# A change to a kernel

A Trainium2 kernel in raw Bass. Each change is traced through the code before it is run; then its result is given, and at the end why.

## The inputs

From the reference program:

~~~python
D_MODEL = 1024
BATCH = 1
SEQ = 1024
DEPTH = 1
DEC_BATCH = 8
DEC_SEQ = 4
PAST_LEN = 1024
PAGE_SIZE = 128
A_HEADS = 8
A_HEAD_DIM = 64
A_ROT_DIM = A_HEAD_DIM // 4
A_PATTERNS = ((128, 1), (512, 4), (2048, 16))
A_MAX_WINDOW = 2048
A_WIDTH = A_HEADS * A_HEAD_DIM
B_HEADS = 8
B_NOPE_DIM = 64
B_ROPE_DIM = 32
B_V_DIM = 64
B_Q_LORA = 384
B_KV_LORA = 256
D_FF = 4 * D_MODEL
PLE_DIM = 256
ROPE_THETA = 500000.0
RMS_EPS = 1e-6
Q_BLOCK = 128
IN_SPLITS = (A_WIDTH, A_WIDTH, A_WIDTH, B_Q_LORA, B_KV_LORA, B_ROPE_DIM, D_MODEL, D_MODEL)
D_IN = sum(IN_SPLITS)
kernel_name = 'hybrid_dilated_mla_decoder_step'
_drawn_inputs = setup_inputs
def setup_inputs(seed: int = 0) -> dict:
    key = jax.random.key(seed)
    ks = jax.random.split(key, 26)
    n_pages = PAST_LEN // PAGE_SIZE
    n_used = DEC_BATCH * n_pages
    n_phys = (5 * n_used + 3) // 4
    wb = min(A_MAX_WINDOW, PAST_LEN)
    f32 = jnp.float32
    def nrm(k, shape, scale=1.0):
        return jax.random.normal(k, shape, f32) * scale
    def gain(k, shape):
        return 1.0 + 0.05 * jax.random.normal(k, shape, f32)
    page_table = jax.random.permutation(ks[6], n_phys)[:n_used].reshape(DEC_BATCH, n_pages).astype(jnp.int32)
    return {
        'x_prompt': nrm(ks[0], (BATCH, SEQ, D_MODEL)),
        'x_sample': nrm(ks[1], (DEC_BATCH, DEC_SEQ, D_MODEL)),
        'cache_win_k': nrm(ks[2], (DEPTH, DEC_BATCH, wb, A_HEADS, A_HEAD_DIM)),
        'cache_win_v': nrm(ks[3], (DEPTH, DEC_BATCH, wb, A_HEADS, A_HEAD_DIM)),
        'cache_ckv': nrm(ks[4], (DEPTH, n_phys, PAGE_SIZE, B_KV_LORA)),
        'cache_kpe': nrm(ks[5], (DEPTH, n_phys, PAGE_SIZE, B_ROPE_DIM)),
        'page_table': page_table,
        'p_prompt': nrm(ks[7], (DEPTH, BATCH, SEQ, PLE_DIM)),
        'p_sample': nrm(ks[8], (DEPTH, DEC_BATCH, DEC_SEQ, PLE_DIM)),
        'g_mix': gain(ks[9], (DEPTH, D_MODEL)),
        'w_in': nrm(ks[10], (DEPTH, D_MODEL, D_IN), D_MODEL ** -0.5),
        'g_q': gain(ks[11], (DEPTH, B_Q_LORA)),
        'w_uq': nrm(ks[12], (DEPTH, B_Q_LORA, B_HEADS * (B_NOPE_DIM + B_ROPE_DIM)), B_Q_LORA ** -0.5),
        'g_kv': gain(ks[13], (DEPTH, B_KV_LORA)),
        'w_uk': nrm(ks[14], (DEPTH, B_KV_LORA, B_HEADS, B_NOPE_DIM), B_KV_LORA ** -0.5),
        'w_uv': nrm(ks[15], (DEPTH, B_KV_LORA, B_HEADS, B_V_DIM), B_KV_LORA ** -0.5),
        'w_oa': nrm(ks[16], (DEPTH, A_WIDTH, D_MODEL), A_WIDTH ** -0.5),
        'w_ob': nrm(ks[17], (DEPTH, B_HEADS * B_V_DIM, D_MODEL), (B_HEADS * B_V_DIM) ** -0.5),
        'w_o': nrm(ks[18], (DEPTH, D_MODEL, D_MODEL), D_MODEL ** -0.5),
        'g_ffn': gain(ks[19], (DEPTH, D_MODEL)),
        'w_up': nrm(ks[20], (DEPTH, D_MODEL, D_FF), D_MODEL ** -0.5),
        'w_down': nrm(ks[21], (DEPTH, D_FF, D_MODEL), D_FF ** -0.5),
        'g_ple': gain(ks[22], (DEPTH, D_MODEL)),
        'w_ple_gate': nrm(ks[23], (DEPTH, D_MODEL, D_MODEL), D_MODEL ** -0.5),
        'w_ple': nrm(ks[24], (DEPTH, PLE_DIM, D_MODEL), PLE_DIM ** -0.5),
        'g_final': gain(ks[25], (D_MODEL,)),
    }
def setup_inputs(seed=0):
    import zlib
    import numpy as np
    out = dict(_drawn_inputs(seed))
    spreads = {}
    factors = {'cache_kpe': 3.624, 'g_q': 8.0, 'g_ple': 22.136}
    for name, (base, spread) in spreads.items():
        noise = np.random.default_rng([zlib.crc32(name.encode()), seed]).standard_normal(out[name].shape)
        drawn = base * np.exp(spread * noise) if base else spread * noise
        out[name] = __import__('jax').numpy.asarray(drawn.astype(out[name].dtype))
    for name, factor in factors.items():
        out[name] = (out[name] * factor).astype(out[name].dtype)
    return out
~~~

## The kernel

This version passes the check below. Parts that the changes do not touch are left out, as marked.

~~~python
from contextlib import ExitStack
import numpy as np
import concourse.bass as bass
from concourse import mybir
F32 = mybir.dt.float32
F32R = mybir.dt.float32r
I32 = mybir.dt.int32
ALU = mybir.AluOpType
ACT = mybir.ActivationFunctionType
P = 128
D = 1024
SEQ = 1024
NSEQ, TDEC = 8, 4
NS = NSEQ * TDEC
T = SEQ + NS
NT = SEQ // P + 1
ROWS = [P] * (NT - 1) + [NS]
NCH = 3
CH = T // NCH
KD = D // P
H = 8
E = 64
# ... lines 23 to 28 left out
PAST, PAGE = 1024, 128
# ... lines 30 to 34 left out
FLOOR = -3e38
# ... lines 36 to 38 left out
BYTES = 4
BASE = 16512
R1 = BASE + 7168
R2 = R1 + 2 * KD * T * BYTES
# ... lines 43 to 47 left out
class Room:
    def __init__(self, nc, start, end=TOP):
        self.nc, self.next, self.end = nc, start, end
    def __call__(self, name, shape, dt=F32):
        size = -(-int(np.prod(shape[1:])) * BYTES // 32) * 32
        assert self.next + size <= self.end, (name, self.next + size, self.end)
        made = self.nc.alloc_sbuf_tensor_at(name, list(shape), dt, offset=self.next)
        self.next += size
        return made
# ... lines 57 to 90 left out
        self.mask_w_c = io["mask_w_c"]
# ... lines 92 to 104 left out
def build(nc, io):
    with ExitStack() as ctx:
        g = Program(nc, io)
        g.stage_sems = []
        def sem(name):
            g.stage_sems.append(nc.alloc_semaphore(name=name))
            return g.stage_sems[-1]
        g.sem = sem
        g.bank = ctx.enter_context(nc.psum_tensor("bank", [P, 8, 512], F32))
# ... lines 114 to 119 left out
        g.v_d = dram("v_d", (T, H * E))
        room = Room(nc, BASE, R1)
        g.ident = room("ident", [P, P])
# ... lines 123 to 135 left out
        room = Room(nc, R1, R2)
        g.h_hi = room("h_hi", [P, KD, T], F32R)
        g.h_lo = room("h_lo", [P, KD, T], F32R)
        room = Room(nc, R_CQ)
        g.cq = room("cq", [P, NT, QL])
        g.ckv_at = room.next
        g.ckv = room("ckv", [P, NT, KL + RD])
        room = Room(nc, R2)
        g.qb_t = room("qb_t", [BH, H, T])
        g.kb_t = room("kb_t", [BH, H, SEQ])
        g.vb = room("vb", [P, NT - 1, H * E])
        g.room_kept = room.next
        g.w_uv_sb = room("w_uv_sb", [P, 2, H * E])
        g.ckv_t = room("ckv_t", [P, 2, T])
        g.kpe_t = room("kpe_t", [RD, NS])
        g.ql_t = room("ql_t", [P, 2, NSEQ, H, TDEC])
        g.qpe_t = room("qpe_t", [RD, NSEQ, H, TDEC])
        g.room_b = room.next
        room = Room(nc, g.room_b, R_CQ)
        g.w_uq_sb = room("w_uq_sb", [P, 3, H * BH])
        g.w_uk_sb = room("w_uk_sb", [P, 2, H * E])
        g.cos_b_sb = room("cos_b_sb", [P, NT, 16])
        g.sin_b_sb = room("sin_b_sb", [P, NT, 16])
        g.g_q_sb = room("g_q_sb", [P, 3])
        g.l_in = g.sem("l_in")
        project_natural(g)
        project_gates(g)
        room = Room(nc, R1, R2)
        g.o_hi = room("o_hi", [P, KD, T], F32R)
        g.o_lo = room("o_lo", [P, KD, T], F32R)
        g.latent_mask = Room(nc, Ahead.start_of("latent") - SEQ * BYTES)("latent_mask", [P, NT - 1, P])
        project_latents(g)
        renew_semaphores(g)
        g.win_nat = Room(nc, g.room_b)("win_nat", [P, 3, NT - 1, H * E // 2])
        g.wqk_in = [g.sem(f"wqk_in{m}") for m in range(4)]
        g.wt_full = g.sem("wt_full")
# ... lines 172 to 178 stand in the diff
        nc.clear_and_free_semaphores(g.stage_sems)
def renew_semaphores(g):
    g.nc.clear_and_free_semaphores(g.stage_sems)
    g.stage_sems.clear()
    g.nc.all_engine_barrier()
def inverse_root(pool, g, out, total, scale, scaled, at, done):
    pool.tensor_scalar(out, total, scale, EPS, ALU.mult, ALU.add).then_inc(scaled, 1)
    pool.wait_ge(scaled, at)
    half = g.nhalf[:out.shape[0], :].to_broadcast(list(out.shape))
    pool.tensor_tensor(out, out, half, ALU.pow).then_inc(done, 1)
def project_natural(g):
    nc = g.nc
    room = Room(nc, R2, R_CQ)
    g.gate_stage_at = room.next
    w_st = room("wn_st", [P, KD, 512])
    g.gate_split_at = room.next + KD * 512 * BYTES
    w_hi = room("wn_hi", [P, 2, KD, 512], F32R)
    w_lo = room("wn_lo", [P, 2, KD, 512], F32R)
    early = Room(nc, room.next)
    nat = early("nat", [P, 3, 512])
    room_after_nat = early.next
    x_nat = room("x_nat", [P, 3, D])
    x_nat_end = room.next
    x_t = room("x_t", [P, 2, KD, P])
    hg = room("hg", [P, 2, KD // 2, P])
    p_nat = room("p_nat", [P, 2, PLE])
    p_t = room("p_t", [P, 2, 2, P])
    diag = room("diag", [P, 2, P])
# ... lines 207 to 212 left out
    square = Room(nc, g.ckv_at)("square", [P, D])
    room = Room(nc, room_after_nat, x_nat_end)
# ... lines 215 to 221 left out
    squared, scaled, rooted, normed, turned, l_step, lat_out, lat_tabs, l_set = map(g.sem, (
        "l_squared", "l_scaled", "l_rooted", "l_normed", "l_turned", "l_step", "l_out", "l_tabs", "l_set"))
    (consts, x_squared, tr, t_copied, hg_ready, hi_done, lo_done, stat_ready, rstd_ready, diag_ready, bc_full,
     bc_got, gain_in, gain_t, set_up, got_gain, p_full, p_got, rstd8_set) = map(g.sem, (
         "consts", "x_squared", "tr", "t_copied", "hg_ready", "hi_done", "lo_done", "stat_ready", "rstd_ready",
         "diag_ready", "bc_full", "bc_got", "gain_in", "gain_t", "set_up", "got_gain", "p_full", "p_got", "rstd8_set"))
    x_in = [g.sem(f"x_in{j}") for j in range(3)]
    x_out = [g.sem(f"x_out{j}") for j in range(2)]
    p_in = [g.sem(f"p_in{j}") for j in range(2)]
    p_out = [g.sem(f"p_out{j}") for j in range(2)]
    wn_in, wn_hi, wn_lo, n_full, n_got, roped, tabs, ra_s = map(
        g.sem, ("wn_in", "wn_hi", "wn_lo", "n_full", "n_got", "roped", "tabs", "ra_s"))
    nat_out = [g.sem(f"nat_out{j}") for j in range(3)]
    g.w_stage = Room(nc, g.gate_stage_at)("w_stage_gates", [P, 2, KD, P])
    split_room(g, Room(nc, g.gate_split_at), "gates")
    gates = g.w_in[0].rearrange("(k p) c -> p k c", p=P)
    dest = {2: (g.q_d, None), 3: (g.k_d, g.win_k_prompt), 4: (g.v_d, g.win_v_prompt)}
    steps = [(b, t) for b in range(5) for t in range(NT)]
    stored = [s for s in steps if s[0] >= 2]
    def written(m, place):
        return 16 * sum(1 if stored[n][0] == 2 else 2 for n in range(place, m, 3))
    def low_block(eng, b):
        n = BLK_COLS[b][1]
        eng.tensor_tensor(w_lo[:, b % 2, :, :n], w_st[:, :, :n], w_hi[:, b % 2, :, :n].bitcast(F32),
                          ALU.subtract).then_inc(wn_lo, 1)
    with nc.Block() as block:
        @block.sync
        def _(sp):
            def load_x(t):
# ... lines 251 to 253 left out
                src = g.x_prompt[0, t * P:(t + 1) * P, :] if t < NT - 1 else g.x_sample.rearrange("n t d -> (n t) d")
                sp.dma_start(x_nat[:ROWS[t], t % 3, :], src).then_inc(x_in[t % 3], 16)
            def load_p(t):
                if t >= 2:
                    sp.wait_ge(p_full, t - 1)
                src = g.p_prompt[0, 0, t * P:(t + 1) * P, :] if t < NT - 1 else g.p_sample[0].rearrange("s t c -> (s t) c")
                sp.dma_start(p_nat[:ROWS[t], t % 2, :], src).then_inc(p_in[t % 2], 16)
# ... lines 261 to 266 left out
            sp.dma_start(g.ident[:, :], g.ident_c).then_inc(consts, 16)
# ... lines 268 to 273 left out
            for tab, src in ((cos_a, g.cos_a_c), (sin_a, g.sin_a_c)):
                sp.dma_start(tab[:, :, :], src).then_inc(tabs, 16)
# ... lines 276 to 287 left out
            for tab, src in ((cos_b, g.cos_b_c), (sin_b, g.sin_b_c)):
                sp.dma_start(tab[:, :, :], src).then_inc(lat_tabs, 16)
# ... lines 290 to 303 left out
            for t in range(NT):
                r = ROWS[t]
                sp.wait_ge(normed, t + 1)
                sp.wait_ge(turned, t + 1)
# ... lines 308 to 315 left out
        def _(pool):
            for n in range(2 * NT):
# ... lines 318 to 320 left out
                pool.tensor_tensor(g.h_lo[where], hg[:, n % 2, :, :ROWS[t]], g.h_hi[where].bitcast(F32),
                                   ALU.subtract).then_inc(lo_done, 1)
# ... lines 323 to 337 left out
        def _(pe):
            def turn_x(t):
                pe.wait_ge(x_in[t % 3], 16 * (t // 3 + 1))
                for half in range(2):
# ... lines 342 to 344 left out
                    for k in range(4):
                        at = (4 * half + k) * P
# ... lines 347 to 395 left out
        def _(act):
# ... lines 397 to 402 left out
            def take(s):
# ... lines 404 to 436 left out
            for t in range(NT):
# ... lines 438 to 440 left out
                act.activation(square[:ROWS[t], :], x_nat[:ROWS[t], t % 3, :], ACT.Square,
                               accum_out=stat[:ROWS[t], t:t + 1]).then_inc(x_squared, 1)
# ... lines 443 to 451 left out
            for s in range(NT - 4, 5 * NT):
# ... lines 453 to 460 left out
                if 2 * NT <= s < 3 * NT:
                    t = s - 2 * NT
                    for which, (x, w) in enumerate(((g.cq, QL), (g.ckv, KL))):
                        if t or which:
                            act.wait_ge(squared, 2 * t + which)
                        act.activation(lat_square[:ROWS[t], :w], x[:ROWS[t], t, :w], ACT.Square,
                                       accum_out=lat_stat[:ROWS[t], which, t:t + 1]).then_inc(squared, 1)
# ... lines 468 to 470 left out
        def _(dve):
# ... lines 472 to 496 left out
            for t in range(NT):
# ... lines 498 to 501 left out
                if t % 3 == 2:
                    dve.wait_ge(bc_full, t + 1)
                    at, w = (t - 2) * P, 2 * P + r
# ... lines 505 to 552 left out
        last = pe.matmul(out, v, a, start=False, stop=n == len(ks) - 1)
# ... lines 554 to 569 left out
def project_gates(g):
    nc = g.nc
    room = Room(nc, g.gate_split_at + KD * 512 * BYTES, g.room_kept)
# ... lines 573 to 580 left out
    with nc.Block() as block:
        @block.sync
        def _(sp):
            def pair(i):
                for j in range(2):
                    sp.wait_ge(g.w_split, i * 2 + U + j - 1)
                    sp.dma_start(g.w_stage[:, j], gates[:, :, bass.ds(i * 256 + GATE_COL + j * P, P)]).then_inc(g.w_loaded[j], 16)
                copy_cache(sp, g, g.cache_win_k, g.win_k_sample, i, 1)
            copy_cache(sp, g, g.cache_win_k, g.win_k_sample, 0, 1)
            load_latent_weights(g, sp)
            with sp.Fori(1, n // 2) as i:
                pair(i)
        @block.gpsimd
        def _(pool):
            def pair(i):
                for j in range(2):
                    pool.wait_ge(g.w_loaded[j], i * 16 + 16)
                    pool.wait_ge(g.full, i * 6 + C + 3 * j - 3)
                    split_weights(pool, g, j, i * 2 + U + j + 1)
            with pool.Fori(1, n // 2) as i:
                pair(i)
        @block.tensor
        def _(pe):
            def pair(i):
                for j in range(2):
                    pe.wait_ge(g.w_split, i * 2 + U + j + 1)
                    for c in range(NCH):
                        if not first(i):
                            pe.wait_ge(g.free, i * 6 + C + 3 * j + c - 5)
                        multiply_chunk(pe, g, 3 * j + c, j, c, [(k, k) for k in range(KD)], g.h_hi, g.h_lo)
            in_pairs(pe, n, pair)
        @block.vector
        def _(dve):
            def pair(i):
                for q in range(6):
                    c = q % 3
                    dve.wait_ge(g.full, i * 6 + C + q + 1)
                    if not (first(i) and q < 2):
                        dve.wait_ge(gate_ready, i * 6 + q - 1)
                    dve.tensor_tensor(scaled[:, q % 2, :], g.bank[:, q, :CH], g.rstd_bc[:, c * CH:(c + 1) * CH],
                                      ALU.mult).then_inc(g.free, 1)
            in_pairs(dve, n, pair)
        @block.scalar
        def _(act):
            def pair(i):
# ... lines 626 to 647 left out
def project_latents(g):
    nc = g.nc
    room = Room(nc, R1, R2)
# ... lines 651 to 662 left out
    with nc.Block() as block:
        @block.sync
        def _(sp):
            sp.wait_ge(cq_full, NT)
            sp.wait_ge(ck_full, NT)
            sp.dma_start(g.latent_mask[:, :, :], g.mask_b_c).then_inc(mask_in, 16)
            sp.wait_ge(mask_in, 16)
        @block.tensor
        def _(pe):
# ... lines 672 to 744 left out
            for c in range(2):
                for h in range(H):
                    at = (c * H + h) * NS
# ... lines 748 to 750 left out
        def _(act):
# ... lines 752 to 758 left out
            for t in range(NT):
                r = ROWS[t]
                for half in range(2):
# ... lines 762 to 765 left out
                    act.activation(q_nat[:r, t % 2, half * QL:(half + 1) * QL], g.bank[:r, n % 4, :QL], ACT.Copy,
                                   scale=root_q[:r, t:t + 1]).then_inc(qg, 1)
# ... lines 768 to 774 left out
        def _(dve):
# ... lines 776 to 812 left out
def attend_prompt(g, kind, ahead):
    nc = g.nc
    window = kind == "window"
    room = Room(nc, R2, ahead.start) if window else Room(nc, g.room_b, ahead.start - SEQ * BYTES)
    sem = lambda name: g.sem(f"{kind[0]}_{name}")
    if window:
        q_t = room("qw_t", [P, H // 2, SEQ])
        k_t = room("kw_t", [P, H // 2, SEQ])
        v = room("vw", [P, NT - 1, H * E])
        head = lambda x, h: x[E * (h % 2):E * (h % 2) + E, h // 2, :]
    else:
        q_t, k_t, v = g.qb_t, g.kb_t, g.vb
        head = lambda x, h: x[:, h, :]
    mask = room(f"{kind}_mask", [P, NT - 1, P]) if window else g.latent_mask
    prob = room(f"{kind}_prob", [P, 4, SEQ])
    prob_t = room(f"{kind}_prob_t", [P, 2, NT - 1, P])
    top = room(f"{kind}_top", [P, 4, 4])
    mask_in, v_in, s_full, s_got, e_done, inv_done, p_ready, t_full, t_got, o_full, o_hi_s, o_got = map(sem, (
        "mask_in", "v_in", "s_full", "s_got", "e_done", "inv_done", "p_ready", "t_full", "t_got", "o_full", "o_hi", "o_got"))
    steps = [(h, i) for h in range(H) for i in reversed(range(NT - 1))]
# ... lines 833 to 840 left out
    N = len(steps)
    with nc.Block() as block:
        @block.sync
        def _(sp):
            if window:
                sp.dma_start(mask[:, :, :], g.mask_w_c).then_inc(mask_in, 16)
                load_queries_and_keys(g, sp, (3,))
                sp.dma_start(v[:, :, :], g.v_d[:SEQ, :].rearrange("(t p) c -> p t c", p=P)).then_inc(v_in, 16)
                sp.wait_ge(g.wt_full, 16)
            ahead.load(g, sp)
            if not window:
                for s in range(NSEQ):
                    sp.wait_ge(o_got, s * (N // NSEQ) + 1)
                    copy_cache(sp, g, g.cache_win_v, g.win_v_sample, s, 1)
        @block.gpsimd
        def _(pool):
            if not window:
                ahead.load_rotary(g, pool)
        @block.tensor
        def _(pe):
            def scores(s):
                h, i = steps[s]
                if s >= 2:
                    pe.wait_ge(s_got, s - 1)
                for at in range(0, (i + 1) * P, 512):
                    w = min(512, (i + 1) * P - at)
                    last = pe.matmul(g.bank[:, 2 * (s % 2) + at // 512, :w], head(q_t, h)[:, i * P:(i + 1) * P],
                                     head(k_t, h)[:, at:at + w], start=True, stop=True)
                last.then_inc(s_full, 1)
            def transposes(s):
                pe.wait_ge(p_ready, s + 1)
                for n, a, b in groups[s]:
                    if n >= 2:
                        pe.wait_ge(t_got, n - 1)
                    for j in range(a, b):
                        last = pe.transpose(g.bank[:, 4 + n % 2, (j - a) * P:(j - a + 1) * P],
                                            prob[:, s % 4, j * P:(j + 1) * P], g.ident[:, :])
                    last.then_inc(t_full, 1)
            def values(s):
                h, i = steps[s]
                if window and s == 0:
                    pe.wait_ge(v_in, 16)
                if s >= 2:
                    pe.wait_ge(o_got, s - 1)
                lo = E * (h % 2)
                for n, a, b in groups[s]:
                    pe.wait_ge(t_got, n + 1)
                    for j in range(a, b):
                        last = pe.matmul(g.bank[lo:lo + E, 6 + s % 2, :P], v[:, j, h * E:(h + 1) * E],
                                         prob_t[:, s % 2, j, :], start=j == 0, stop=j == i)
                last.then_inc(o_full, 1)
            if window:
                turn_window(pe, g)
                for odd in range(2):
                    pe.wait_ge(g.wt_got[odd], 8)
            for s in range(3):
                scores(s)
            for s in range(N):
                if s + 3 < N:
                    scores(s + 3)
                transposes(s)
                if s >= 1:
                    values(s - 1)
            values(N - 1)
        @block.vector
        def _(dve):
            def largest(s):
                h, i = steps[s]
                w = (i + 1) * P
                dve.wait_ge(s_full, s + 1)
                if s >= 4:
                    dve.wait_ge(t_full, groups[s - 4][-1][0] + 1)
                dve.tensor_tensor_reduce(out=prob[:, s % 4, :w],
                                         in0=g.bank[:, 2 * (s % 2):2 * (s % 2) + 2, :].rearrange("p a b -> p (a b)")[:, :w],
                                         in1=mask[:, NT - 2 - i:, :].rearrange("p a b -> p (a b)"),
                                         scale=-1.0, scalar=-FLOOR, op0=ALU.add, op1=ALU.min,
                                         accum_out=top[:, s % 4, 0:1]).then_inc(s_got, 1)
            def divide(s):
                h, i = steps[s]
                w = (i + 1) * P
                dve.wait_ge(e_done, s + 1)
                dve.reciprocal(top[:, s % 4, 3:4], top[:, s % 4, 2:3]).then_inc(inv_done, 1)
                dve.wait_ge(inv_done, s + 1)
                dve.tensor_scalar(prob[:, s % 4, :w], prob[:, s % 4, :w], top[:, s % 4, 3:4], None, ALU.mult).then_inc(p_ready, 1)
            def take(s):
                h, i = steps[s]
                lo = E * (h % 2)
                tile = h // 2 + (0 if window else H // 2)
                place = (slice(lo, lo + E), tile, slice(i * P, (i + 1) * P))
                dve.wait_ge(o_full, s + 1)
                dve.tensor_copy(g.o_hi[place], g.bank[lo:lo + E, 6 + s % 2, :P]).then_inc(o_hi_s, 1)
                dve.wait_ge(o_hi_s, s + 1)
                dve.tensor_tensor(g.o_lo[place], g.bank[lo:lo + E, 6 + s % 2, :P], g.o_hi[place].bitcast(F32),
                                  ALU.subtract).then_inc(o_got, 1)
            if window:
                take_window(g, 1, dve.tensor_copy, dve, q_t, k_t)
                dve.wait_ge(mask_in, 16)
            largest(0)
            largest(1)
            for s in range(N):
                divide(s)
                if s + 2 < N:
                    largest(s + 2)
                if s >= 2:
                    take(s - 2)
            take(N - 2)
            take(N - 1)
        @block.scalar
        def _(act):
            def exponent(s):
                h, i = steps[s]
                w = (i + 1) * P
                act.wait_ge(s_got, s + 1)
                act.activation(prob[:, s % 4, :w], prob[:, s % 4, :w], ACT.Exp, scale=-1.0, bias=top[:, s % 4, 0:1],
                               accum_out=top[:, s % 4, 2:3]).then_inc(e_done, 1)
            if window:
                take_window(g, 0, lambda out, src: act.activation(out, src, ACT.Copy), act, q_t, k_t)
            exponent(0)
            exponent(1)
            for s in range(N):
                if s >= 2:
                    act.wait_ge(o_full, s - 1)
                for n, a, b in groups[s]:
                    act.wait_ge(t_full, n + 1)
                    act.activation(prob_t[:, s % 2, a:b, :].rearrange("p a b -> p (a b)"),
# ... lines 966 to 971 stand in the diff
        if m >= 3:
            sp.wait_ge(g.wt_full, 4 * (m - 2))
        src = (g.q_d, g.k_d)[x][:SEQ, half * 256:(half + 1) * 256]
        sp.dma_start(g.win_nat[:, m % 3], src.rearrange("(t p) c -> p t c", p=P)).then_inc(g.wqk_in[m], 16)
def turn_window(pe, g):
    for n in range(16):
        m, tile, quad = n // 4, n // 2 % 2, n % 2
        pe.wait_ge(g.wqk_in[m], 16)
        if n >= 4:
            pe.wait_ge(g.wt_got[n % 2], n // 2 - 1)
        for t in range(4):
            last = pe.transpose(g.bank[:, 4 + n % 4, t * P:(t + 1) * P],
                                g.win_nat[:, m % 3, 4 * quad + t, tile * P:(tile + 1) * P], g.ident[:, :])
        last.then_inc(g.wt_full, 1)
def take_window(g, odd, copy, eng, q_t, k_t):
    for n in range(odd, 16, 2):
# ... lines 988 to 994 stand in the diff
        size = 2 * SK * H * E if kind == "window" else NPAGE * (KL + RD) + NSEQ * NPAGE
        return TOP // 32 * 32 - size * BYTES
    def __init__(self, g, kind):
        self.kind, self.start = kind, self.start_of(kind)
        room = Room(g.nc, self.start)
        if kind == "window":
            self.keys, self.vals = (room(f"ws_{n}0", [P, SK, H * E]) for n in ("keys", "vals"))
            self.k_in, self.v_in = ([g.sem(f"ws_{n}_in{j}") for j in range(3)] for n in "kv")
        else:
            self.keys = self.vals = room("ls_keys0", [P, NPAGE, KL + RD])
            self.pages = room("ls_pages", [1, NSEQ * NPAGE], I32)
            self.k_in, self.v_in = ([g.sem(f"ls_{n}_in{j}") for j in range(4)] for n in ("ckv", "kpe"))
            self.pages_in = g.sem("pages_in")
    def load(self, g, sp):
        if self.kind == "window":
            load_cached_window(sp, g.cache_win_k, 0, self.keys, self.k_in[0])
            load_cached_window(sp, g.cache_win_v, 0, self.vals, self.v_in[0])
        else:
            sp.dma_start(self.pages[:, :], g.page_table.rearrange("(a s) n -> a (s n)", a=1)).then_inc(self.pages_in, 16)
            sp.wait_ge(self.pages_in, 16)
            load_pages(sp, self.pages, 0, g.cache_ckv, self.keys[:, :, :KL], self.k_in[0])
    def load_rotary(self, g, pool):
        pool.wait_ge(self.pages_in, 16)
        load_pages(pool, self.pages, 0, g.cache_kpe, self.keys[:, :, KL:], self.v_in[0])
def load_cached_window(sp, cache, s, dst, arrived):
    far = cache[0, s, 0:PAST // 2].rearrange("(m r) h e -> m r (h e)", r=16)
    for r in range(4):
        sp.dma_start(dst[32 * r:32 * r + 32, 0, :], far[:, r, :]).then_inc(arrived, 16)
    sp.dma_start(dst[:, 1:, :], cache[0, s, PAST // 2:].rearrange("(a p) h e -> p a (h e)", p=P)).then_inc(arrived, 16)
# ... lines 1024 to 1027 left out
def attend_sample(g, kind, ahead):
    nc = g.nc
    window = kind == "window"
    tag = "ws" if window else "ls"
    tiles = SK if window else NPAGE
    width = tiles * P + TDEC
    vcols = H * E if window else KL
    room = Room(nc, R2, RW if window else g.room_kept)
    sem = lambda name: g.sem(f"{tag}_{name}")
    if window:
        keys = [ahead.keys] + [room("ws_keys1", [P, SK, H * E])]
        vals = [ahead.vals] + [room(f"ws_vals{j}", [P, SK, H * E]) for j in (1, 2)]
        unit_room(g, Room(nc, RW, RX), "tail")
        key_t = room("ws_key_t", [P, H // 2, width])
# ... lines 1042 to 1046 left out
        v_new_in = [sem(f"v_new_in{j}") for j in range(3)]
    else:
        keys = [ahead.keys] + [room(f"ls_keys{j}", [P, NPAGE, KL + RD]) for j in (1, 2, 3)]
        vals = keys
        key_t = room("ls_key_t", [P, 2, width])
        pe_t = room("ls_pe_t", [RD, width])
        v_new = room("ls_v_new", [TDEC, NSEQ, KL])
        o_t = room("ls_o_t", [P, 2, H, NSEQ, TDEC])
    mask = room(f"{tag}_mask", [NS, width])
    masked = room(f"{tag}_masked", [NS, width])
    prob = room(f"{tag}_prob", [NS, width])
    prob_t = room(f"{tag}_prob_t", [P, tiles + 1, NS])
    top = room(f"{tag}_top", [NS, 2, 4])
    o_nat = room(f"{tag}_o_nat", [NS, vcols])
    (c_in, new_full, new_got, q_set, k_full, s_full, s_got, e_done, inv_done, p_ready,
     pt_full, pt_got, o_full, o_taken, ot_full, ot_got, o_hi_s) = map(sem, (
         "c_in", "new_full", "new_got", "q_set", "k_full", "s_full", "s_got", "e_done",
         "inv_done", "p_ready", "pt_full", "pt_got", "o_full", "o_taken", "ot_full", "ot_got", "o_hi"))
    k_got = [sem(f"k_got{odd}") for odd in range(2)]
    k_in, v_in = ahead.k_in, ahead.v_in
# ... lines 1067 to 1070 left out
    def take_keys(eng, s, odd):
        copy = eng.tensor_copy if odd else lambda out, src: eng.activation(out, src, ACT.Copy)
        if s >= 1:
            eng.wait_ge(s_full, s)
        for n in range(odd, tiles, 2):
# ... lines 1076 to 1081 left out
            last.then_inc(k_got[odd], 1)
    def exponent(act, s):
        act.wait_ge(s_got, s + 1)
        if s >= 1:
            act.wait_ge(pt_full, s)
        act.activation(prob[:, :], masked[:, :], ACT.Exp, scale=-1.0, bias=top[:, s % 2, 0:1], accum_out=top[:, s % 2, 2:3]).then_inc(e_done, 1)
    scores_flat = g.bank[:NS, 0:3, :].rearrange("p a b -> p (a b)")[:, :width]
    with nc.Block() as block:
        @block.sync
        def _(sp):
            sp.dma_start(mask[:, :], g.mask_ws_c if window else g.mask_ls_c).then_inc(c_in, 16)
            if window:
                sp.dma_start(q_new[:, :], g.q_d[SEQ:, :]).then_inc(c_in, 16)
                sp.dma_start(k_new[:, :], g.k_d[SEQ:, :]).then_inc(c_in, 16)
                sp.dma_start(v_new[:, 0, :], g.v_d[SEQ:SEQ + TDEC, :]).then_inc(v_new_in[0], 16)
            else:
                sp.dma_start(v_new[:, :, :], g.ckv_sample[0].rearrange("s t c -> t s c")).then_inc(c_in, 16)
            for s in range(1, NSEQ):
                j, jv = s % k_ring, s % v_ring
                if window:
# ... lines 1102 to 1104 left out
                    if s >= v_ring:
                        sp.wait_ge(o_full, s - v_ring + 1)
                    load_cached_window(sp, g.cache_win_v, s, vals[jv], v_in[jv])
                    sp.dma_start(v_new[:, jv, :], g.v_d[SEQ + s * TDEC:SEQ + (s + 1) * TDEC, :]).then_inc(v_new_in[jv], 16)
# ... lines 1109 to 1111 left out
                else:
                    if s >= k_ring:
                        sp.wait_ge(o_full, s - k_ring + 1)
# ... lines 1115 to 1118 left out
        def _(pool):
            if window:
                for j in range(2):
                    pool.wait_ge(g.w_loaded[j], (g.turns + 2) * 16)
                    split_weights(pool, g, j, g.units + j + 1)
            else:
                for s in range(1, NSEQ):
                    j = s % v_ring
                    if s >= v_ring:
                        pool.wait_ge(o_full, s - v_ring + 1)
                    load_pages(pool, ahead.pages, s, g.cache_kpe, keys[j][:, :, KL:], v_in[j])
        @block.tensor
        def _(pe):
            def turn_tile(s, n):
                if n == 0:
                    pe.wait_ge(k_in[s % k_ring], kv_count * (s // k_ring + 1))
                    if not window:
                        pe.wait_ge(v_in[s % v_ring], kv_count * (s // v_ring + 1))
# ... lines 1137 to 1144 left out
            def scores(s):
                for odd in range(2):
                    pe.wait_ge(k_got[odd], (s + 1) * each[odd])
# ... lines 1148 to 1171 left out
            def values(s, n):
                if n == 0:
                    if window:
                        pe.wait_ge(v_in[s % v_ring], kv_count * (s // v_ring + 1))
                        pe.wait_ge(v_new_in[s % v_ring], 16 * (s // v_ring + 1))
                    pe.wait_ge(pt_got, s + 1)
                    if s >= 1:
                        pe.wait_ge(o_taken, s)
                if n < tiles:
                    pe.matmul(g.bank[:NS, 6, :vcols], prob_t[:, n, :], vals[s % v_ring][:, n, :vcols], start=n == 0, stop=False)
                else:
                    pe.matmul(g.bank[:NS, 6, :vcols], prob_t[:TDEC, tiles, :], v_new[:, s % v_ring if window else s, :],
                              start=False, stop=True).then_inc(o_full, 1)
# ... lines 1185 to 1193 left out
            if window:
                pe.wait_ge(c_in, n_const)
                for x in (q_new, k_new):
                    for k in range(4):
                        at = (0 if x is q_new else P) + k * NS
# ... lines 1199 to 1216 left out
            if not window:
                pe.wait_ge(ot_got, NSEQ)
                for h in range(H):
                    lo = E * (h % 2)
# ... lines 1221 to 1225 left out
        def _(act):
            for s in range(2):
                take_keys(act, s, 0)
                if s == 0:
                    exponent(act, s)
            for s in range(NSEQ):
                if s + 2 < NSEQ:
                    take_keys(act, s + 2, 0)
                if s + 1 < NSEQ:
                    exponent(act, s + 1)
        @block.vector
        def _(dve):
# ... lines 1238 to 1245 left out
            if window:
# ... lines 1247 to 1250 left out
                for h in range(H):
                    lo, k = E * (h % 2), h // 2
# ... lines 1253 to 1259 left out
            def largest(s):
                dve.wait_ge(s_full, s + 1)
                if s >= 1:
                    dve.wait_ge(e_done, s)
                dve.tensor_tensor_reduce(out=masked[:, :], in0=scores_flat, in1=mask[:, :], scale=-1.0, scalar=-FLOOR,
                                         op0=ALU.add, op1=ALU.min, accum_out=top[:, s % 2, 0:1]).then_inc(s_got, 1)
            def divide(s):
                dve.wait_ge(e_done, s + 1)
                dve.reciprocal(top[:, s % 2, 3:4], top[:, s % 2, 2:3]).then_inc(inv_done, 1)
                dve.wait_ge(inv_done, s + 1)
                dve.tensor_scalar(prob[:, :], prob[:, :], top[:, s % 2, 3:4], None, ALU.mult).then_inc(p_ready, 1)
# ... lines 1271 to 1276 left out
            def take_result(s):
                dve.wait_ge(ot_full, s + 1)
                if window:
                    at = SEQ + s * TDEC
                    for odd in range(2):
                        lo = E * odd
                        src = g.bank[lo:lo + E, 7, 0:160].rearrange("p (a c) -> p a c", c=NS + 2 * TDEC)[:, :, odd * TDEC:(odd + 1) * TDEC]
                        place = (slice(lo, lo + E), slice(0, H // 2), slice(at, at + TDEC))
                        dve.tensor_copy(g.o_hi[place], src).then_inc(o_hi_s, 1)
                        dve.wait_ge(o_hi_s, 2 * s + odd + 1)
                        last = dve.tensor_tensor(g.o_lo[place], src, g.o_hi[place].bitcast(F32), ALU.subtract)
# ... lines 1288 to 1312 left out
            if not window:
                dve.wait_ge(ot_full, NSEQ + 1)
                for odd in range(2):
                    lo = E * odd
                    src = g.bank[lo:lo + E, 5 + odd, :P].rearrange("p (a c) -> p a c", a=4)
                    place = (slice(lo, lo + E), slice(H // 2, H), slice(SEQ, T))
# ... lines 1319 to 1322 left out
    def __init__(self, g, kind, w, act, out=None, gain=None, per_unit=3):
        self.kind, self.w, self.act, self.out, self.gain, self.per_unit = kind, w, act, out, gain, per_unit
        self.prev = g.steps[-1] if g.steps else None
# ... lines 1326 to 1332 left out
def run_tail(g):
    nc = g.nc
    room = Room(nc, RM)
    g.hg, g.tmp = room("f_hg", [P, 2, CH]), room("f_tmp", [P, 2, CH])
    g.gate_in_sb = room("f_gates", [P, 2, 2, CH])
    room = Room(nc, R1, R2)
    h = (room("h2_hi", [P, KD, T], F32R), room("h2_lo", [P, KD, T], F32R))
    room = Room(nc, R2, RW)
    z = (room("z_hi", [P, KD, T], F32R), room("z_lo", [P, KD, T], F32R))
    room = Room(nc, R2, RW)
    a = (room("a_hi", [P, KD, T], F32R), room("a_lo", [P, KD, T], F32R))
    room = Room(nc, R2, RW)
# ... lines 1345 to 1363 left out
    g.steps = []
# ... lines 1365 to 1372 left out
    steps = g.steps
    with nc.Block() as block:
        @block.sync
        def _(sp):
            sp.dma_start(g.x[:, :, :], g.xt_d).then_inc(g.x_in, 16)
            for st in steps:
                def pair(i, st=st):
# ... lines 1380 to 1400 left out
        def _(pool):
            for st in steps:
                def pair(i, st=st):
# ... lines 1404 to 1428 left out
        def _(pe):
            for st in steps:
# ... lines 1431 to 1434 left out
                def pair(i, st=st):
# ... lines 1436 to 1449 left out
        def _(dve):
            dve.memset(g.rstd_bc[:, :], 0.0).then_inc(g.clear_s, 1)
            for st in steps:
# ... lines 1453 to 1466 left out
                take = {"merge": take_merge, "residual": take_residual, "up": take_up, "ple": take_embedding}[st.kind]
# ... lines 1468 to 1472 left out
        def _(act):
            for q in range(2):
                load_gates(act, g, 0, q)
            for st in steps:
# ... lines 1477 to 1481 left out
                def pair(i, st=st, last=False):
# ... lines 1483 to 1513 left out
        out, src = g.y[:r, t % 3, :], g.bank[:r, 2 * (t % 3):2 * (t % 3) + 2, :].rearrange("p a b -> p (a b)")
# ... lines 1515 to 1519 left out
    for half, w in enumerate((g.w_oa, g.w_ob)):
# ... lines 1521 to 1541 left out
    src = g.gate_d.rearrange("a k p t -> k p a t")[bass.ds(i * 2 + q // 3, 1), :, :, c * CH:(c + 1) * CH]
# ... lines 1543 to 1546 left out
        for half in range(2):
# ... lines 1548 to 1638 left out
        last = pe.matmul(g.bank[:ROWS[t], 7, t:t + 1], total[:, t * P:t * P + ROWS[t]], g.ones[:, 0:1], start=True, stop=True)
# ... lines 1640 to 1652 left out
    for b, (bank, a, z) in enumerate(((6, 0, 512), (7, 512, 1024), (6, 1024, T))):
# ... lines 1654 to 1685 left out
        half = rot // 2
# ... lines 1687 to 1694 left out
    far = np.array([16 * m + r for r in range(4) for m in range(32)])
# ... lines 1696 to 1714 left out
~~~

## The check

Each version is built for the chip and then run in the instruction-level simulator with its race detector on. The run must end, and the outputs must be finite and agree with the reference within bounds. A version can fail by a data race, a semaphore race, a deadlock, NaN or inf, wrong values, a read of memory that it has not written, or a refusal by the build. The simulator fills memory that was never written with NaN and refuses most reads of bytes that still belong to an earlier tile.

## Change 1, to the kernel above

~~~diff
--- before.py
+++ after.py
@@ -172,7 +172,10 @@
         g.wt_got = [g.sem(f"wt_got{odd}") for odd in range(2)]
         for kind in ("latent", "window"):
             ahead = Ahead(g, kind)
-            attend_prompt(g, kind, ahead)
+            if kind == "window":
+                attend_window(g, ahead)
+            else:
+                attend_prompt(g, kind, ahead)
             attend_sample(g, kind, ahead)
         renew_semaphores(g)
         run_tail(g)
@@ -966,6 +969,183 @@
                                    g.bank[:, 4 + n % 2, :(b - a) * P], ACT.Copy).then_inc(t_got, 1)
                 if s + 2 < N:
                     exponent(s + 2)
+RES = 4
+MW = P // RES
+FAR = (NT - 3) * MW
+def far_columns(i):
+    return max(0, i - 1) * MW
+def attend_window(g, ahead):
+    nc = g.nc
+    room = Room(nc, R2, ahead.start)
+    sem = lambda name: g.sem(f"w_{name}")
+    q_c = room("qw_c", [P, H // 2, SEQ])
+    k_c = room("kw_c", [P, H // 2, RES, SEQ // RES])
+    v_near = room("vw_near", [P, NT - 1, H * E])
+    v_far = room("vw_far", [P, RES, 2, H * E])
+    mask_nat = room("window_mask_nat", [P, NT - 1, P])
+    mask = room("window_mask", [P, FAR + 2 * P])
+    prob = room("window_prob", [P, 2, 3, FAR + 2 * P])
+    prob_t = room("window_prob_t", [P, 2, 2, 4, P])
+    top = room("window_top", [P, 2, 3, 4])
+    assert room.next <= g.room_b
+    (mask_in, mask_set, v_in, s_full, s_got, e_done, inv_done, p_ready, t_full, t_got, o_full, o_hi_s, o_got) = map(sem, (
+        "mask_in", "mask_set", "v_in", "s_full", "s_got", "e_done", "inv_done", "p_ready", "t_full", "t_got", "o_full",
+        "o_hi", "o_got"))
+    steps = [(pair, i) for pair in range(H // 2) for i in reversed(range(NT - 1))]
+    N = len(steps)
+    def width(i):
+        return far_columns(i) + (2 * P if i else P)
+    def turned(i):
+        f = far_columns(i)
+        return ([("prev", f)] if i else []) + [("own", f + (P if i else 0))] + [("far", c) for c in range(0, f, P)]
+    with nc.Block() as block:
+        @block.sync
+        def _(sp):
+            for r in range(RES):
+                src = g.mask_w_c.rearrange("(m r) b k -> r m b k", r=RES)[r]
+                sp.dma_start(mask_nat[r * MW:(r + 1) * MW, :, :], src).then_inc(mask_in, 16)
+            load_queries_and_keys(g, sp, (3,))
+            for r in range(RES):
+                src = g.v_d[:SEQ, :].rearrange("(j m r) c -> r m j c", m=MW, r=RES)[r]
+                sp.dma_start(v_near[r * MW:(r + 1) * MW, :, :], src).then_inc(v_in, 16)
+            for k in range(2):
+                src = g.v_d[k * 512:(k + 1) * 512, :].rearrange("(p r) c -> p r c", r=RES)
+                sp.dma_start(v_far[:, :, k, :], src).then_inc(v_in, 16)
+            sp.wait_ge(g.wt_full, 16)
+            ahead.load(g, sp)
+        @block.tensor
+        def _(pe):
+            def scores(s):
+                pair, i = steps[s]
+                f = far_columns(i)
+                if s >= 2:
+                    pe.wait_ge(s_got, 2 * s - 2)
+                for r in range(RES if f else 0):
+                    for side in range(2):
+                        lo = E * side
+                        pe.matmul(g.bank[r * MW:(r + 1) * MW, 2 * (s % 2) + side, :f], q_c[lo:lo + E, pair, i * P + r * MW:i * P + (r + 1) * MW],
+                                  k_c[lo:lo + E, pair, r, :f], start=True, stop=True)
+                for j in range(max(0, i - 1), i + 1):
+                    at = f + (j - max(0, i - 1)) * P
+                    for side in range(2):
+                        lo = E * side
+                        last = pe.matmul(g.bank[:, 2 * (s % 2) + side, at:at + P], q_c[lo:lo + E, pair, i * P:(i + 1) * P],
+                                         k_c[lo:lo + E, pair, :, j * MW:(j + 1) * MW], start=True, stop=True)
+                last.then_inc(s_full, 1)
+            def transposes(s):
+                pair, i = steps[s]
+                for side in range(2):
+                    pe.wait_ge(p_ready, 2 * s + side + 1)
+                    if s >= 1:
+                        pe.wait_ge(t_got, 2 * s - 1 + side)
+                    for n, (what, at) in enumerate(turned(i)):
+                        last = pe.transpose(g.bank[:, 4 + side, n * P:(n + 1) * P], prob[:, side, s % 3, at:at + P], g.ident[:, :])
+                    last.then_inc(t_full, 1)
+            def values(s):
+                pair, i = steps[s]
+                f = far_columns(i)
+                if s == 0:
+                    pe.wait_ge(v_in, 96)
+                if s >= 8 and s % 4 == 0:
+                    pe.wait_ge(o_got, s // 4 - 1)
+                pe.wait_ge(t_got, 2 * s + 2)
+                at = (i % 4) * P
+                blocks = turned(i)
+                for n, (what, c) in enumerate(blocks):
+                    if what != "far":
+                        j = i - 1 if what == "prev" else i
+                        for side in range(2):
+                            lo, h = E * side, 2 * pair + side
+                            last = pe.matmul(g.bank[lo:lo + E, 6 + s // 4 % 2, at:at + P], v_near[:, j, h * E:(h + 1) * E],
+                                             prob_t[:, s % 2, side, n, :], start=n == 0, stop=n == len(blocks) - 1)
+                        continue
+                    rows = min(P, f - c)
+                    for r in range(RES):
+                        for side in range(2):
+                            lo, h = E * side, 2 * pair + side
+                            last = pe.matmul(g.bank[lo:lo + E, 6 + s // 4 % 2, at + r * MW:at + (r + 1) * MW],
+                                             v_far[:rows, r, c // P, h * E:(h + 1) * E],
+                                             prob_t[:rows, s % 2, side, n, r * MW:(r + 1) * MW],
+                                             start=False, stop=n == len(blocks) - 1 and r == RES - 1)
+                last.then_inc(o_full, 1)
+            turn_window(pe, g)
+            for odd in range(2):
+                pe.wait_ge(g.wt_got[odd], 8)
+            scores(0)
+            scores(1)
+            for s in range(N):
+                transposes(s)
+                if s + 2 < N:
+                    scores(s + 2)
+                if s >= 1:
+                    values(s - 1)
+            values(N - 1)
+        @block.vector
+        def _(dve):
+            def largest(s, side):
+                w = width(steps[s][1])
+                dve.wait_ge(s_full, s + 1)
+                if s >= 3:
+                    dve.wait_ge(t_full, 2 * (s - 3) + side + 1)
+                dve.tensor_tensor_reduce(out=prob[:, side, s % 3, :w], in0=g.bank[:, 2 * (s % 2) + side, :w],
+                                         in1=mask[:, FAR + 2 * P - w:], scale=-1.0, scalar=-FLOOR, op0=ALU.add, op1=ALU.min,
+                                         accum_out=top[:, side, s % 3, 0:1]).then_inc(s_got, 1)
+            def divide(s, side):
+                w = width(steps[s][1])
+                dve.wait_ge(e_done, 2 * s + side + 1)
+                dve.reciprocal(top[:, side, s % 3, 3:4], top[:, side, s % 3, 2:3]).then_inc(inv_done, 1)
+                dve.wait_ge(inv_done, 2 * s + side + 1)
+                dve.tensor_scalar(prob[:, side, s % 3, :w], prob[:, side, s % 3, :w], top[:, side, s % 3, 3:4], None,
+                                  ALU.mult).then_inc(p_ready, 1)
+            def take(n):
+                pair, i = steps[4 * n + 3]
+                place = lambda x: x[:, pair, i * P:(i + 4) * P].rearrange("p (a m r) -> p a r m", a=4, r=RES)
+                src = g.bank[:, 6 + n % 2, :].rearrange("p (a r m) -> p a r m", a=4, r=RES)
+                dve.wait_ge(o_full, 4 * n + 4)
+                dve.tensor_copy(place(g.o_hi), src).then_inc(o_hi_s, 1)
+                dve.wait_ge(o_hi_s, n + 1)
+                dve.tensor_tensor(place(g.o_lo), src, place(g.o_hi).bitcast(F32), ALU.subtract).then_inc(o_got, 1)
+            dve.wait_ge(mask_in, 64)
+            for r in range(RES):
+                rows = slice(r * MW, (r + 1) * MW)
+                dve.tensor_copy(mask[rows, :FAR].rearrange("p (b m) -> p b m", m=MW),
+                                mask_nat[rows, :NT - 3, :].rearrange("p b (m r) -> p b m r", r=RES)[:, :, :, r])
+            dve.tensor_copy(mask[:, FAR:].rearrange("p (b r m) -> p b r m", b=2, r=RES),
+                            mask_nat[:, NT - 3:, :].rearrange("p b (m r) -> p b r m", r=RES)).then_inc(mask_set, 1)
+            take_window(g, 1, dve.tensor_copy, dve, q_c, k_c)
+            dve.wait_ge(mask_set, 1)
+            for s in range(2):
+                for side in range(2):
+                    largest(s, side)
+            for s in range(N):
+                for side in range(2):
+                    divide(s, side)
+                    if s + 2 < N:
+                        largest(s + 2, side)
+                if s >= 5 and s % 4 == 1:
+                    take((s - 5) // 4)
+            take(N // 4 - 1)
+        @block.scalar
+        def _(act):
+            def exponent(s, side):
+                w = width(steps[s][1])
+                act.wait_ge(s_got, 2 * s + side + 1)
+                act.activation(prob[:, side, s % 3, :w], prob[:, side, s % 3, :w], ACT.Exp, scale=-1.0,
+                               bias=top[:, side, s % 3, 0:1], accum_out=top[:, side, s % 3, 2:3]).then_inc(e_done, 1)
+            take_window(g, 0, lambda out, src: act.activation(out, src, ACT.Copy), act, q_c, k_c)
+            for s in range(2):
+                for side in range(2):
+                    exponent(s, side)
+            for s in range(N):
+                if s >= 2:
+                    act.wait_ge(o_full, s - 1)
+                for side in range(2):
+                    act.wait_ge(t_full, 2 * s + side + 1)
+                    n = len(turned(steps[s][1]))
+                    act.activation(prob_t[:, s % 2, side, :n, :].rearrange("p a b -> p (a b)"),
+                                   g.bank[:, 4 + side, :n * P], ACT.Copy).then_inc(t_got, 1)
+                    if s + 2 < N:
+                        exponent(s + 2, side)
 def load_queries_and_keys(g, sp, jobs):
     for m in jobs:
         x, half = divmod(m, 2)
@@ -988,7 +1168,12 @@
         m, tile, quad = n // 4, n // 2 % 2, n % 2
         x, half = divmod(m, 2)
         eng.wait_ge(g.wt_full, n + 1)
-        copy((q_t, k_t)[x][:, 2 * half + tile, quad * 512:(quad + 1) * 512], g.bank[:, 4 + n % 4, :]).then_inc(g.wt_got[odd], 1)
+        src = g.bank[:, 4 + n % 4, :]
+        if x == 0:
+            copy(q_t[:, 2 * half + tile, quad * 512:(quad + 1) * 512].rearrange("p (a r m) -> p a r m", a=4, r=RES),
+                 src.rearrange("p (a m r) -> p a r m", a=4, r=RES)).then_inc(g.wt_got[odd], 1)
+        else:
+            copy(k_t[:, 2 * half + tile, :, quad * P:(quad + 1) * P], src.rearrange("p (c r) -> p r c", r=RES)).then_inc(g.wt_got[odd], 1)
 class Ahead:
     @staticmethod
     def start_of(kind):
~~~

### Trace

1. The hunks, in order.
 - Hunk 1: kind "window" now calls `attend_window`; "latent" keeps `attend_prompt`.
 - Hunk 2: constants RES=4, MW=32, FAR=6·32=192 (NT=9). It adds `attend_window`, with new tiles q_c, k_c, v_near, v_far, mask_nat, mask, prob, prob_t, top. Banks 0-3 hold scores, 4-5 transposes, 6-7 values. There are thirteen semaphores, and 16 steps (pair, i), i from 7 down to 0.
 - Hunk 3: `take_window` writes q and k in residue order into q_c and k_c.

2. Space. Is `assert room.next <= g.room_b` met?
 - From R2, room_b lies at 33792+32768+16384+4096+8448+128+2048+1024 = 98688.
 - The new tiles take 4·16384 + 4096 + 1792 + 10752 + 8192 + 96 = 90464.
 - The assert holds by 8224 bytes, so win_nat at room_b is not touched.

3. Layout of queries and keys.
 - q_c stores position 128a+4m+r at column 128a+32r+m. k_c[.., r, c] stores key 4c+r.
 - At i=7, f=6·32=192, so `k_c[lo:lo+E, pair, r, :f]` covers keys below 768 with residue r. The output lands on partitions 32r..32r+31, where the queries of residue r sit.
 - Near blocks 6 and 7 go to columns 192..447, inside a 512-column bank. At i=1, f=0 and width is 256; at i=0 width is 128.
 - Keys in blocks up to i-2 are at least 129 back, beyond the (128, 1) pattern. The remaining dilations 4 and 16 both keep the residue mod 4, so no needed key is dropped.

4. The mask.
 - Rows are loaded by `"(m r) b k -> r m b k"`, matching the query order. Blocks 0..5 give 192 far columns picked at residue r; blocks 6 and 7 give the 256 near ones.
 - `mask[:, FAR + 2 * P - w:]` starts at 0 for i=7, at 192 for i=1 and at 320 for i=0, the diagonal block.
 - The four loads add 64, which is what `mask_in` is waited for. `mask_set` rises on the last copy only; VectorE is a strict FIFO, so the four far copies stand ahead of it.

5. The values.
 - v_near holds key 128j+4m+r at partition 32r+m, as the transposed near probabilities do. v_far[p, r, k] holds key 512k+4p+r, which is far column 128k+p.
 - At i=7 the second far block has rows=min(128, 192-128)=64, and only those are multiplied. Its transpose reads columns 128..255, all written since w=448.
 - Six value DMAs give 96, equal to the wait.

6. PSUM bits. Could a later start destroy a finished neighbour in bank 6 or 7?
 - By the Trainium skill's page on PSUM, a first matmul clears bits over bank × quadrants, not data. Each step's group ends before the next step's begins, and the two sides occupy different quadrants. The far matmuls have start=False onto columns whose bits the near matmul set, so they add.
 - Nothing is lost.

7. Reuse of banks and slots.
 - Scores at s=2 wait `s_got` 2, both sides of step 0.
 - Transposes at s=1 wait `t_got` 1 and 2, the copies of step 0.
 - Values at s=8 wait `o_got` 1, after `take(0)`; at s=12 they wait 2.
 - ScalarE at s=2 waits `o_full` 1 before it rewrites prob_t slot 0. prob slot 0 is rewritten at s=3 after `t_full` 1 or 2.
 - These counts all match.

8. Progress, run queue by queue. Does each wait get its increment without depending on itself?
 - PE issues `scores(0)` and `scores(1)`. Each does `last.then_inc(s_full, 1)` once, after both loops, so s_full=2.
 - VectorE runs `largest(0,0)`, `largest(0,1)`, `largest(1,0)`, `largest(1,1)`, so s_got=4. ScalarE's four exponents give e_done=4.
 - VectorE enters the loop at s=0: `divide(0,0)` finds e_done≥1 and gives p_ready=1. Next in its queue is `largest(s + 2, side)`, that is `largest(2,0)`, with `dve.wait_ge(s_full, s + 1)`, here s_full≥3.

9. Who supplies the third s_full?
 - PE's loop at s=0 reads `transposes(s)` first, then `scores(s + 2)`. Inside `transposes(0)`, side 0 waits `p_ready` 1 and passes, giving t_full=1.
 - Side 1 executes `pe.wait_ge(p_ready, 2 * s + side + 1)`, p_ready≥2.
 - The second p_ready comes only from `divide(0,1)`. VectorE's program places that after `largest(2,0)`.
 - So VectorE waits for PE's `scores(2)`, PE waits for VectorE's `divide(0,1)`, and each is behind the other's wait in its own stream.

10. Can anything break the ring?
 - The increments of s_full are only in `scores`, and those of p_ready only in `divide`. Waits are taken in program order in each engine's stream. PE's pull-ahead, in the skill's tensor engine page, concerns only weight loads, so `scores(2)` cannot pass the blocked wait.
 - ScalarE copies side 0 (t_got=1). Its `exponent(2,0)` then waits `s_got` 5, while s_got stays at 4. It is stuck too and offers no way out.
 - The ring is closed on every schedule.

11. Contrast with `attend_prompt`. It issues `scores(s + 3)` before `transposes(s)` and divides a whole step with one p_ready before `largest(s + 2)`, so no such ring exists there. Splitting the step into two sides, with `largest(2,0)` ahead of `divide(0,1)` on VectorE and both sides of `transposes(0)` ahead of `scores(2)` on PE, creates the dependence.

12. Remaining places.
 - `take_window`'s four-dimensional copies keep element counts: 512 to 4·4·32 and 4·128. Both odd and even users wait `wt_full` n+1 as before.
 - Small tiles of K=64, M=32 start at partitions 0/64 and 0/32/64/96, which are legal tile positions.
 - `take` reads a full bank whose four slices, columns 0..511, have all been written after `o_full` 4n+4.

13. Weighing. Layout, masks, accumulation and space hold as printed, and no unordered access appears before the first loop trip. The ring at s=0 between `largest(2,0)` and the side 1 wait of `transposes(0)` is certain and met first in the window phase. The forecast is a hang.

Verdict before the run: it deadlocks (chance of passing: 3 in 100).

### Result

The version deadlocked.

~~~text
DeadlockException: Deadlock detected!
simulate(): machine quiescent with 59 timeline(s) still parked — deadlock:
  core 0 I-10342: parked on SemWait { wait: SyncWait { sync_type: semaphore, id: 164, ant_name: Some("w_s_got"), wait_mode: sem_ge_imm, wait_value: Some(5), wait_reg: None }, receive_overhead_ns: 8 }
  core 0 I-10628: parked on SemWait { wait: SyncWait { sync_type: semaphore, id: 97, ant_name: Some("barrier_Pool_Activation_PE_DVE_SP_release"), wait_mode: sem_ge_imm, wait_value: Some(1), wait_reg: None }, receive_overhead_ns: 0 }
  core 0 I-10630: parked on SemWait { wait: SyncWait { sync_type: semaphore, id: 96, ant_name: Some("barrier_Pool_Activation_PE_DVE_SP_gather"), wait_mode: sem_ge_imm, wait_value: Some(4), wait_reg: None }, receive_overhead_ns: 8 }
[cut]
~~~

## Trying a fix

Step 9 found this fault. The message, which is cut, shows `w_s_got` waiting for 5: that is ScalarE's `exponent(2, 0)` from step 10, starved by `largest(2, 0)`. The repair must let `scores(2)` run before the side 1 wait for `p_ready` 2.

~~~diff
--- before.py
+++ after.py
@@ -1075,7 +1075,7 @@
             scores(1)
             for s in range(N):
-                transposes(s)
                 if s + 2 < N:
                     scores(s + 2)
+                transposes(s)
                 if s >= 1:
                     values(s - 1)
~~~

`scores(s + 2)` needs `s_got` 2s+2, which `largest(s, 1)` gives two trips earlier, so it no longer depends on `divide(s, 1)`. `largest(s + 2, side)` then needs only these scores and the transposes of step s-1. All counts, banks and slots stay as they were. The chief risk is a wrong value or a race in the new layout that the hang hid; the layouts and masks recount correctly. Chance of passing: 85 in 100.

The patched version passed the check.

The run confirms the new order in the simulator; the patched version was not run on a chip. It cures the fault and keeps the change; `transposes(s)` now stands behind `scores(s + 2)`. Both divides before the two `largest(s + 2, side)` would also open the ring (not run), so the early `scores(2)` that the try says the repair "must" allow is one way, not the only one. The forecast's "two trips earlier" fails for s = 0 and 1, whose `largest` calls precede the loop.

## Why change 1 failed

The deciding rule is that a blocked wait holds what stands behind it in its stream. The runs bear it out: `w_s_got` never reached 5, and issuing `scores(s + 2)` ahead of `transposes(s)` ended the hang. The Trainium skill's hang guide lists an unsatisfiable set of waits as a cause of kernel hangs, so a chip should hang as well (not run). Before the change, the window phase ran `attend_prompt`, whose scores ran ahead of the transposes and whose steps were not divided in halves.

The trace in hindsight. The forecast was right, and for the right cause: steps 8 to 10 decided it. Step 10 also predicted the printed wait, that of `exponent(2,0)`. Step 1 miscounts the steps: `steps` has four pairs times eight values of i, so 32 and not 16. Step 12 calls all of `take_window`'s copies four-dimensional, but those of the keys, `"p (c r) -> p r c"`, have three dimensions. Neither slip bears on the ring. Recounted, the 90464 and 98688 bytes, the 8224 spare, the mask offsets 0, 192 and 320, and the waits in step 7 agree with the code. Step 2's byte counts rest on printed constants alone: `Room` sizes a tile from `shape[1:]`, and `BH` and `RD` are only partition counts in the tiles before `room_b`. The deadlock itself settles nothing about layout, masks or accumulation. The patched version changes only the order of two calls and passes, so those held in the simulator's check.

To carry over. When a step is split into two halves that share one producer signal, replay the first loop trip in every engine's issue order. Check that the two engines do not each hold the other's signal behind a wait: either the work giving the next step's signal is issued before the wait on the second half, or the second half's signal is given before the wait for the next step.
